# A change to a kernel

A Trainium2 kernel in raw Bass. Each change is traced through the code before it is run; then its result is given, and at the end why.

## The inputs

From the reference program:

~~~python
D_MODEL = 1024
BATCH = 1
SEQ = 256
DEPTH = 2
N_MIXERS = 2
Q_BLOCK = 128
ROPE_THETA = 10000.0
NORM_EPS = 1e-6
DIFF_HEAD_DIM = 64
DIFF_HEADS = D_MODEL // (2 * DIFF_HEAD_DIM)
DIFF_QK_WIDTH = DIFF_HEADS * 2 * DIFF_HEAD_DIM
DIFF_V_DIM = 2 * DIFF_HEAD_DIM
DIFF_V_WIDTH = DIFF_HEADS * DIFF_V_DIM
MLA_NOPE = 128
MLA_ROPE = 64
MLA_QK_DIM = MLA_NOPE + MLA_ROPE
MLA_V = 128
MLA_HEADS = D_MODEL // MLA_V
MLA_Q_LORA = 3 * D_MODEL // 8
MLA_KV_LORA = D_MODEL // 4
MLA_A_WIDTH = MLA_Q_LORA + MLA_KV_LORA + MLA_ROPE
N_GROUPS = 8
EXPERTS_PER_GROUP = 8
N_EXPERTS = N_GROUPS * EXPERTS_PER_GROUP
TOP_K = 2
EXPERT_FF = D_MODEL // 4
DEPTH_2 = 1
HEAD_DIM = 64
N_HEADS_SWA = D_MODEL // (2 * HEAD_DIM)
N_KV_SWA = max(1, N_HEADS_SWA // 4)
N_HEADS_FOX = D_MODEL // (2 * HEAD_DIM)
WINDOW = 128
BLOCK = 128
D_FF = ((8 * D_MODEL // 3 + 127) // 128) * 128
CONV_WIDTH = 3
EPS = 1e-6
NEG = -1e30
Q_A = N_HEADS_SWA * HEAD_DIM
KV_A = N_KV_SWA * HEAD_DIM
F_B = N_HEADS_FOX
def setup_inputs(seed=0):
    out = dict(first_inputs(seed))
    for name, value in second_inputs(seed + 1).items():
        if name != "x":
            out[name + "_2"] = value
    return out
def setup_inputs(seed=0):
    import zlib
    import numpy as np
    out = dict(_drawn_inputs(seed))
    spreads = {}
    factors = {'diff_lambda_k2': 4.106,
     'mla_q_a_norm': 5.603,
     'mla_kv_a_norm': 2.992,
     'mla_q_norm': 7.694,
     'mla_k_norm': 5.313,
     'moe_b_group': 3.882,
     'moe_b_expert': 3.93,
     'b_ada_2': 3.371,
     'g_attn_2': 7.717,
     'b_f_2': 3.42,
     'sinks_2': 170.309,
     'g_mlp_2': 4.803,
     'conv_b_2': 8.0}
    for name, (base, spread) in spreads.items():
        noise = np.random.default_rng([zlib.crc32(name.encode()), seed]).standard_normal(out[name].shape)
        drawn = base * np.exp(spread * noise) if base else spread * noise
        out[name] = __import__('jax').numpy.asarray(drawn.astype(out[name].dtype))
    for name, factor in factors.items():
        out[name] = (out[name] * factor).astype(out[name].dtype)
    return out
~~~

## The kernel

This version passes the check below. Parts that the changes do not touch are left out, as marked.

~~~python
import math
from contextlib import ExitStack
import numpy as np
import concourse.bass as bass
from concourse import mybir
ALU = mybir.AluOpType
ACT = mybir.ActivationFunctionType
F32 = mybir.dt.float32
I32 = mybir.dt.int32
AX = mybir.AxisListType.X
P = 128
S = 256
# ... lines 13 to 37 left out
HEADS = 8
# ... lines 39 to 74 left out
    diagonal, earlier = np.where(k <= q, q - k, FAR), np.where(q + P - k < WINDOW, q + P - k, FAR)
    dist = np.concatenate([diagonal, earlier, diagonal], 1)
    before = (np.arange(P)[:, None] < np.arange(P)[None, :]).astype(np.float32)
# ... lines 78 to 82 left out
def build(nc, t, out):
    with ExitStack() as ctx:
# ... lines 85 to 105 left out
        BC = sb("BC", [P, 10240])
# ... lines 107 to 112 left out
        for name, width in KEPT.items():
            at[name] = konst[:, offset:offset + width]
            offset += width
        ident, ones, before = at["ident"], at["ones"], at["before"]
        later = {}
        for name, width in LATER.items():
# ... lines 119 to 145 left out
        bank = [ctx.enter_context(nc.psum_tensor(f"bank{i}", [P, NB], F32)) for i in range(8)]
# ... lines 147 to 202 left out
        def norm_stage(tile_ready, gain, shift=None, extra=(), late_root=False, half_rows=None):
# ... lines 204 to 235 left out
            def turn(pe, tt):
                if late_root:
                    tile_ready(pe, tt)
                else:
                    pe.wait_ge(*scaled(tt + 1))
                rows = X if late_root else hn
                for c in range(DC):
                    i = nc.tensor.transpose(bank[4 + 2 * tt + c // 4][:, (c % 4) * P:(c % 4 + 1) * P],
                                            rows[:, tt, c:D:DC], ident)
                    if c % 4 == 3:
                        i.then_inc(turned.sem, 1)
# ... lines 247 to 268 left out
            st.square, st.root, st.scale, st.turn, st.evac, st.tile = square, root, scale, turn, evac, tile
# ... lines 270 to 272 left out
        def close_tensor(pe, products, norm):
            products.product(pe, 0)
            norm.turn(pe, 0)
# ... lines 276 to 316 left out
        def close_tensor_short(pe, products, norm, warm=0):
# ... lines 318 to 321 left out
            norm.turn(pe, 0)
# ... lines 323 to 327 left out
        class OutStage:
# ... lines 329 to 336 left out
            def turn_bank(self, tt, g):
                return bank[((2, 3), (5, 7))[tt][g]]
            def turn_heads(self, pe, tt, g, heads_ready):
                heads_ready(pe, tt, g)
                for k in range(4):
                    c = 4 * g + k
                    i = nc.tensor.transpose(self.turn_bank(tt, g)[:, k * P:(k + 1) * P], hn[:, tt, c * P:(c + 1) * P], ident)
                i.then_inc(self.turned.sem, 1)
            def evac_heads(self, eng, tt, g):
                eng.wait_ge(*self.turned(2 * tt + g + 1))
                dst = hT[:, 4 * g:4 * g + 4, tt * P:(tt + 1) * P]
                ps = self.turn_bank(tt, g)[:, :].rearrange("p (c s) -> p c s", c=4)
# ... lines 349 to 440 left out
        def project_stage(name, ready, lhs, blocks, evac, fold=None, sbanks=(0, 1, 2, 3), turn_next=None, parted=None,
                          column=None, second=None, amid=None):
            st = Stage()
            copied = shared("product_copied", TT * len(blocks))
# ... lines 445 to 448 left out
            def tensor(pe):
                for n, (w, parts) in enumerate(blocks):
                    if n >= 2:
                        pe.wait_ge(*copied(2 * (n - 1)))
# ... lines 453 to 492 left out
            def drain(eng):
                for n, (w, parts) in enumerate(blocks):
                    block_ready(eng, n)
                    for tt in range(TT):
                        evac(eng, n, tt, ps(n, tt)[:, 0:w]).then_inc(copied.sem, 1)
                    if fold:
                        fold(eng, n)
            st.tensor, st.drain, st.copied = tensor, drain, copied
# ... lines 501 to 510 left out
                        return a[:, 0:cn * wd].rearrange("p (c n) -> p c n", c=cn)
                    u = plan(view, src[:, c0:c0 + cn, col0 + n0:col0 + n0 + wd])
                    parts.append((u, view, cn, False))
                blocks.append((wd, parts))
            return blocks
        def turn_stage(name, ready, jobs, by=None, fill_ready=None, banks=(4, 5), signal="turn_done"):
            st = Stage()
            fills = jobs if isinstance(jobs[0], list) else [jobs[i:i + 2] for i in range(0, len(jobs), 2)]
            by_scalar = [f % 2 == 1 if by is None else f in by for f in range(len(fills))]
            turned, out_v, out_a = (shared(signal, len(fills)), shared("turn_out_v", by_scalar.count(False)),
                                    shared("turn_out_a", by_scalar.count(True)))
            def left(eng, f):
                (eng.wait_ge(*(out_a if by_scalar[f] else out_v)(by_scalar[0:f + 1].count(by_scalar[f]))))
            def tensor(pe, first=0, last=len(fills)):
                if first == 0:
                    ready(pe)
                for f in range(first, last):
                    if f >= len(banks):
                        left(pe, f - len(banks))
                    if fill_ready:
                        fill_ready(pe, f)
                    for k, (src, w, dst, scale) in enumerate(fills[f]):
                        for tt in range(TT):
                            i = nc.tensor.transpose(bank[banks[f % len(banks)]][0:w, k * S + tt * P:k * S + (tt + 1) * P],
                                                    src(tt), ident)
                    i.then_inc(turned.sem, 1)
            def evac(eng, scalar, first, last):
                for f, fill in enumerate(fills):
                    if by_scalar[f] != scalar or not first <= f < last:
                        continue
                    eng.wait_ge(*turned(f + 1))
                    for k, (src, w, dst, scale) in enumerate(fill):
                        ps = bank[banks[f % len(banks)]][0:w, k * S:(k + 1) * S]
                        if scalar and scale is not None:
                            i = nc.scalar.activation(dst, ps, ACT.Identity, scale=scale)
                        elif scalar:
                            i = nc.scalar.activation(dst, ps, ACT.Copy)
                        elif scale is not None:
                            i = nc.vector.tensor_scalar(dst, ps, scale, None, ALU.mult)
                        else:
                            i = nc.vector.tensor_copy(dst, ps)
                    i.then_inc((out_a if scalar else out_v).sem, 1)
            def vector(dve, first=0, last=len(fills)):
                evac(dve, False, first, last)
            def scalar(act, first=0, last=len(fills)):
                evac(act, True, first, last)
            def done(eng):
                eng.wait_ge(*out_v(by_scalar.count(False)))
                eng.wait_ge(*out_a(by_scalar.count(True)))
            st.tensor, st.vector, st.scalar, st.ready, st.left = tensor, vector, scalar, done, left
            return st
# ... lines 562 to 568 stand in the diff
            outs = 1 if mix else maps
            by_channel = out.by_channel
            scored, masked, maxed = (shared("head_scored", maps * items), shared("head_masked", maps * items),
                                     shared("head_maxed", TT * sink))
            exped, mixed, turned = (shared("head_exped", items), shared("head_mixed", items if mix or by_channel else 0),
                                    shared("head_turned", items))
            copied, summed, stored = (shared("head_copied", items), shared("head_summed", items),
                                      shared("head_stored", items))
            nmax, den, rden, dsink = (stat[:, a:a + 6].rearrange("p (b m) -> p b m", b=3) for a in (16, 24, 32, 40))
            turned_p = turned_in.rearrange("p (b s) -> p b s", b=3)
# ... lines 579 to 585 stand in the diff
                ready(pe)
                def score(i):
                    tt, h, w = place(i)
                    if i >= ahead:
                        pe.wait_ge(*masked(maps * (i - ahead + 1)))
                    if beside:
                        beside.keys_ready(pe, i)
                    if head_turned:
                        head_turned(pe, i)
                    for m in range(maps):
                        pairs = heads[h][0][m]
                        for j, (q, k) in enumerate(pairs):
                            x = nc.tensor.matmul(scores(i, m)[:, 0:w], q(tt), k(0, w), start=(j == 0),
                                                 stop=(j == len(pairs) - 1))
                        x.then_inc(scored.sem, 1)
# ... lines 601 to 611 stand in the diff
                    tt, h, w = place(i)
                    pe.wait_ge(*copied(i + 1))
                    if i >= 1:
                        pe.wait_ge(*stored(i))
                    dv_w = P // outs
                    if by_channel:
                        for j in range(tt + 1):
                            for m in range(outs):
                                x = nc.tensor.matmul(out_bank[m * dv_w:(m + 1) * dv_w, 0:P], heads[h][1](j, m),
                                                     turned_p[:, i % 3, m * w + j * P:m * w + (j + 1) * P],
                                                     start=(j == 0), stop=(j == tt))
                        x.then_inc(summed.sem, 1)
                        return
                    for m in range(outs):
                        for j in range(tt + 1):
                            x = nc.tensor.matmul(out_bank[:, m * dv_w:(m + 1) * dv_w],
                                                 turned_p[:, i % 3, m * w + j * P:m * w + (j + 1) * P], heads[h][1](j, m),
                                                 start=(j == 0), stop=(j == tt))
                    x.then_inc(summed.sem, 1)
                for i in range(ahead):
                    score(i)
                if filler:
# ... lines 634 to 643 stand in the diff
                        last_values.second_tile(pe, i)
                    if filler and i == HEADS - 1:
                        pe.wait_ge(*last_values.copied(TT))
                    if filler and i == HEADS + 2:
                        filler.bank_read(pe)
                    if beside:
                        beside.tensor(pe, i + 1)
                    out.tensor(pe, i, heads_out)
                    sum_v(i)
                out.tensor_end(pe, heads_out)
            def heads_out(eng, tt, g):
                if by_channel:
                    eng.wait_ge(*stored(HEADS * tt + g + 1))
                elif heads_ready:
                    heads_ready(eng, tt, g)
                else:
                    eng.wait_ge(*stored(HEADS * tt + 4 * g + 4))
            def vector(dve):
                def mask(i):
                    tt, h, w = place(i)
                    if i >= 3:
                        dve.wait_ge(*turned(i - 2))
                    for m in range(maps):
                        over_scale = bias(i, m, dve)
                        dve.wait_ge(*scored(maps * i + m + 1))
                        nc.vector.tensor_tensor_reduce(
                            out=SC[:, i % 3, m, 0:w], in0=scores(i, m)[:, 0:w], in1=over_scale, scale=-scale,
                            scalar=3e38, op0=ALU.add, op1=ALU.min, accum_out=nmax[:, i % 3, m:m + 1]).then_inc(masked.sem, 1)
                    if h < sink:
                        dve.wait_ge(*masked(maps * (i + 1)))
                        dv.done(nc.vector.tensor_tensor(nmax[:, i % 3, :], nmax[:, i % 3, :], nsink[:, 2 * h:2 * h + 2],
                                                        ALU.min))
                        nc.vector.tensor_tensor(dsink[:, i % 3, :], nmax[:, i % 3, :], nsink[:, 2 * h:2 * h + 2],
                                                ALU.subtract).then_inc(maxed.sem, 1)
                def weigh(i):
                    tt, h, w = place(i)
                    dve.wait_ge(*exped(i + 1))
                    if h < sink:
                        dv.done(nc.vector.tensor_tensor(den[:, i % 3, :], den[:, i % 3, :], dsink[:, i % 3, :], ALU.add))
                    if i >= 3 and not by_channel:
                        dve.wait_ge(*stored(i - 2))
                    dv.done(nc.vector.reciprocal(rden[:, i % 3, 0:maps], den[:, i % 3, 0:maps]))
                    if by_channel:
                        for m in range(maps):
                            x = nc.vector.tensor_scalar(SC[:, i % 3, m, 0:w], SC[:, i % 3, m, 0:w],
                                                        rden[:, i % 3, m:m + 1], None, ALU.mult)
                        x.then_inc(mixed.sem, 1)
                    if mix:
                        dv.done(nc.vector.scalar_tensor_tensor(out=rden[:, i % 3, 1:2], in0=rden[:, i % 3, 1:2],
                                                               scalar=lam[:, 3:4], in1=den[:, i % 3, 0:1],
                                                               op0=ALU.mult, op1=ALU.mult))
                        nc.vector.scalar_tensor_tensor(out=SC[:, i % 3, 0, 0:w], in0=SC[:, i % 3, 1, 0:w],
                                                       scalar=rden[:, i % 3, 1:2], in1=SC[:, i % 3, 0, 0:w],
                                                       op0=ALU.mult, op1=ALU.add).then_inc(mixed.sem, 1)
                def store(i):
                    tt, h, w = place(i)
                    dve.wait_ge(*summed(i + 1))
                    dst = hn[:, tt, h * P:(h + 1) * P]
                    if by_channel:
                        x = nc.vector.tensor_copy(dst, out_bank[:, 0:P])
                    elif outs == 1:
                        x = nc.vector.tensor_scalar(dst, out_bank[:, 0:P], rden[:, i % 3, 0:1], None, ALU.mult)
                    else:
                        x = nc.vector.tensor_tensor(dst.rearrange("p (m d) -> p m d", m=2),
                                                    out_bank[:, 0:P].rearrange("p (m d) -> p m d", m=2),
                                                    rden[:, i % 3, :].unsqueeze(2).broadcast_to([P, 2, P // 2]), ALU.mult)
                    x.then_inc(stored.sem, 1)
                mask(0)
                if last_turned:
                    last_turned(dve, 0)
                mask(1)
                if last_turned:
                    last_turned(dve, 1)
                weigh(0)
                for i in range(items):
                    if i >= 1:
                        store(i - 1)
                    if by_channel and i + 1 < items:
                        weigh(i + 1)
                    if i + 2 < items:
                        mask(i + 2)
                    if not by_channel and i + 1 < items:
                        weigh(i + 1)
                    if beside:
                        beside.vector(dve, i)
                    out.vector(dve, i)
                store(items - 1)
                out.vector_end(dve)
            def scalar(act):
                def exps(i):
                    tt, h, w = place(i)
                    if h < sink:
                        act.wait_ge(*maxed(sink * tt + h + 1))
                    for m in range(maps):
                        if h >= sink:
                            act.wait_ge(*masked(maps * i + m + 1))
                        x = nc.scalar.activation(SC[:, i % 3, m, 0:w], SC[:, i % 3, m, 0:w], ACT.Exp, scale=-1.0,
                                                 bias=nmax[:, i % 3, m:m + 1], accum_out=den[:, i % 3, m:m + 1])
                    if h < sink:
                        x = nc.scalar.activation(dsink[:, i % 3, :], dsink[:, i % 3, :], ACT.Exp)
                    x.then_inc(exped.sem, 1)
                def copy(i):
                    tt, h, w = place(i)
# ... lines 747 to 758 stand in the diff
                        last_values.copy(act, 1)
                    if filler and i == HEADS:
                        filler.scalar(act)
                    if beside:
                        beside.scalar(act, i)
                    if squares and i >= 1:
                        act.wait_ge(*stored(i))
                        squares(act, i - 1)
                    out.scalar(act, i)
                if squares:
                    act.wait_ge(*stored(items))
                    squares(act, items - 1)
            def done(eng):
                eng.wait_ge(*stored(items))
            st.tensor, st.vector, st.scalar, st.ready, st.masked = tensor, vector, scalar, done, masked
            st.scored = scored
            return st
        n_loaded = [0]
        def start_sync(sp):
            def ld(dst, src, signal=loaded):
                sp.dma_start(dst, src).then_inc(signal.sem, 16)
                if signal is loaded:
                    n_loaded[0] += 16
            x = t["x"][0].rearrange("(t p) d -> p t d", p=P)
            ld(X[:, 0, :], x[:, 0, :], x_in[0])
            view, src = units[0][0:2]
            ld(view(slot(0))[:, 0:2, :], src[:, 0:2, :], first_half_in)
            ld(gains[:, 0, :, :], t["attn_norm"].rearrange("l (p c) -> p l c", c=DC), first)
            ld(view(slot(0))[:, 2:4, :], src[:, 2:4, :], unit_full[0])
            load_unit(sp, 1)
            ld(X[:, 1, :], x[:, 1, :], x_in[1])
            for u in range(2, 4):
                load_unit(sp, u)
            ld(gains[:, 1, :, :], t["ffn_norm"].rearrange("l (p c) -> p l c", c=DC))
            ld(konst[:, P:], t["constants"][:, P:sum(KEPT.values())])
            ld(BC[:, 384:384 + ROT], t["diff_q_norm"][0].partition_broadcast(P))
            ld(BC[:, 448:448 + ROT], t["diff_k_norm"][0].partition_broadcast(P))
            for k, name in enumerate(("q1", "k1", "q2", "k2")):
                ld(BC[:, k * ROT:(k + 1) * ROT], t["diff_lambda_" + name][0].partition_broadcast(P))
            ld(ccol, t["c_2"].rearrange("a (p c) -> p (a c)", c=DC))
            ld(subln, t["diff_subln"].rearrange("a p -> p a"))
            ld(sinks, t["sinks_2"].partition_broadcast(P))
            ld(qk_gain[:, 0, :], t["mla_q_norm"][0, NOPE:MLA_QK].partition_broadcast(P))
            ld(qk_gain[:, 1, :], t["mla_k_norm"][0, NOPE:MLA_QK].partition_broadcast(P))
            ld(mla_gain[:, 0:3], t["mla_q_a_norm"].rearrange("a (p c) -> p (a c)", c=3))
            ld(mla_gain[:, 3:5], t["mla_kv_a_norm"].rearrange("a (p c) -> p (a c)", c=2))
            ld(mla_gain[:, 5:6], t["mla_q_norm"][0:1, 0:NOPE].rearrange("a p -> p a"))
            ld(mla_gain[:, 6:7], t["mla_k_norm"][0:1, 0:NOPE].rearrange("a p -> p a"))
            for layer in range(2):
                ld(router_b[:, layer, 0:GROUPS], t["moe_b_group"][layer].partition_broadcast(P))
                ld(router_b[:, layer, GROUPS:], t["moe_b_expert"][layer].partition_broadcast(P))
# ... lines 810 to 864 left out
        def values_left(eng):
            eng.wait_ge(*p1.copied(2 * len(in_blocks)))
            eng.wait_ge(*last_values.copied(1))
# ... lines 868 to 870 left out
        def square_qk(act, n):
            if n >= 4:
                return
            for tt in range(TT):
                j = 2 * n + tt
                act.wait_ge(*p1.copied(j + 1))
# ... lines 877 to 879 left out
        p1 = project_stage("p1", n1.tile, lambda c, tt: hT[:, c, tt * P:(tt + 1) * P], in_blocks, copy_qkv,
                           square_qk, turn_next=lambda pe: n1.turn(pe, 1), parted=first_half_in, column=n1.column)
# ... lines 882 to 923 left out
        class Conditioning:
            def __init__(self, g, at_bank, spread=DC):
                self.g, self.bank, self.units, self.spread = g, bank[at_bank], [], spread
                self.copied, self.stored = shared("mod_copied", 1), shared("mod_stored", 16)
# ... lines 928 to 958 left out
            def scalar(self, act):
# ... lines 960 to 962 left out
                nc.scalar.activation(modrow[:, :], self.bank[:, :], ACT.Copy).then_inc(self.copied.sem, 1)
                act.wait_ge(*self.copied(1))
                act.dma_start(mod_dram[self.g * UNIT:(self.g + 1) * UNIT].rearrange("(q n) -> q n", q=4),
                              modrow[0:P:32, :]).then_inc(self.stored.sem, 16)
            def bank_read(self, eng):
                eng.wait_ge(*self.copied(1))
# ... lines 969 to 972 left out
        class LastValues:
            def __init__(self):
                src = w_in.rearrange("(p c) n -> p c n", c=DC)
                self.units = [take(RING + EXTRA + 1 + g, self.view, src[:, 4 * g:4 * g + 4, 3072 - NB:3072]) for g in range(2)]
                self.first, self.copied = shared("head_summed", 1), shared("product_copied", TT)
# ... lines 978 to 983 left out
            def first_tile(self, pe):
                pe.wait_ge(*p1.copied(2 * 4))
# ... lines 986 to 995 left out
            def copy(self, act, tt):
                if tt == 0:
                    act.wait_ge(*self.first(1))
                else:
                    act.wait_ge(*done_with(self.units[1]))
                nc.scalar.activation(v_rows[:, tt, NB:D], bank[2][:, :], ACT.Copy,
                                     scale=n1.rstd[:, tt:tt + 1]).then_inc(self.copied.sem, 1)
# ... lines 1003 to 1044 left out
        a1 = attention_stage("a1", a1_ready, [diff_head(h) for h in range(HEADS)], ROT ** -0.5, causal_bias, o1,
                             filler=cond1, mix=True, squares=sub_squares, scores_first=True, head_turned=a1_head_turned,
                             heads_ready=lambda eng, tt, g: eng.wait_ge(*n_out(2 * tt + g + 1)))
        def moe(layer, name, x_ready, x_free, rows_free, slots_free, early, after_norm=None,
# ... lines 1049 to 1146 left out
            def tensor(pe):
# ... lines 1148 to 1155 left out
                nrm.turn(pe, 1)
# ... lines 1157 to 1587 left out
            def sync(sp):
# ... lines 1589 to 1630 left out
                ring_first = list(range(4, 4 + early))
# ... lines 1632 to 1645 left out
                for m in range(4 + early, KEPT_SLOTS):
# ... lines 1647 to 1715 left out
        def latent_scalar(act, k):
            a, b = a_parts[k]
            act.wait_ge(*pa.copied(2 * k + 2))
# ... lines 1719 to 1721 left out
        pa = project_stage("pa", n2.tile, hT_lhs, square_units(t["mla_w_a"][0], A_WIDTH), copy_a, latent_scalar,
                           turn_next=lambda pe: n2.turn(pe, 1), column=n2.column, amid=lambda pe: t3.tensor(pe, 0, 2))
# ... lines 1724 to 1734 left out
        t3 = turn_stage("t3", lambda pe: pe.wait_ge(*pa.copied(2)),
                        [q_turns[0:2], q_turns[2:], kv_turns], by=(),
                        fill_ready=lambda pe, f: pe.wait_ge(*pa.copied(2 if f < 2 else 4)))
# ... lines 1738 to 1764 left out
        def q_left(pe, tt):
            t3.ready(pe)
            pe.wait_ge(*pq.copied(6))
        def last_q_left(pe):
            pe.wait_ge(*pq.copied(8))
# ... lines 1770 to 1780 left out
        def heads_scalar(act, j):
            x, qk, n = l_items[j]
            act.wait_ge(*l_pe(2))
            act.wait_ge(*(pkv if qk else pq).copied(2 * n + 2))
# ... lines 1785 to 1824 left out
                nc.vector.tensor_tensor(t2_[:, :, :, 0:32], rope[:, :, :, 32:64], sn[:, :, :, 0:32], ALU.mult)
                dv.done(nc.vector.tensor_tensor(t2_[:, :, :, 32:64], rope[:, :, :, 0:32], sn[:, :, :, 32:64], ALU.mult))
                dv.done(nc.vector.tensor_tensor(t1_, t1_, t2_, ALU.add))
                if j >= 1:
                    scale_heads(j - 1)
            scale_heads(len(l_items) - 1)
        nopeT = BC[:, 0:16 * S].rearrange("p (h k s) -> p h k s", h=HEADS, k=2)
        peT = BC[:, 16 * S:32 * S].rearrange("p (h k s) -> p h k s", h=HEADS, k=2)
        l_order = [(0, 0), (0, 1), (1, 0), (0, 2), (1, 1), (0, 3), (1, 2), (0, 4), (1, 3), (0, 5), (1, 4), (0, 6), (1, 5), (0, 7),
                   (1, 6), (1, 7)]
        l_jobs = []
        for k, h in l_order:
            x = (q_l, k_l)[k]
            l_jobs.append((lambda tt, x=x, h=h: x[:, tt, h, 0:NOPE], P, nopeT[:, h, k, :], mla_gain[:, 5 + k:6 + k]))
            l_jobs.append((lambda tt, x=x, h=h: x[:, tt, h, NOPE:], ROT, peT[0:ROT, h, k, :], None))
        def l_normed(pe, f):
            k, h = l_order[f]
            pe.wait_ge(*l_qk(4 * k + h // L_HEADS + 1))
        t4 = turn_stage("t4", lambda pe: None, l_jobs, by=[f for f, (k, h) in enumerate(l_order) if k == 0 or h < 2],
                        fill_ready=l_normed, banks=(4, 5, 6, 7))
        K5, Q7, K6, K7 = (l_order.index(kh) for kh in ((1, 5), (0, 7), (1, 6), (1, 7)))
        def latents_tensor(pe):
            t4.tensor(pe, 0, 4)
            pe.wait_ge(*pkv.copied(8))
            cond2.tensor(pe, 4, 6)
            t4.tensor(pe, 4, 6)
            cond2.tensor(pe, 6, 8)
            t4.tensor(pe, 6)
        def latent_head_turned(pe, i):
            if i < HEADS:
                t4.left(pe, l_order.index((0, i)))
                t4.left(pe, l_order.index((1, i)))
            if i == 2:
                t4.left(pe, Q7)
                t4.left(pe, K5)
            if i == 3:
                t4.left(pe, K6)
            if i == HEADS - 1:
                cond2.bank_read(pe)
        def last_keys_turned(dve, k):
            t4.vector(dve, (K6, K7)[k], (K6, K7)[k] + 1)
        def rotary_zero_gpsimd(pool):
            m1.ready(pool, 1)
            pool.wait_ge(*n2.rooted(TT))
            nc.gpsimd.memset(BC[ROT:P, 16 * S:32 * S], 0.0).then_inc(pe_zeroed.sem, 1)
        def latents_ready(pe):
            pe.wait_ge(*pe_zeroed(1))
        def latent_head(h):
            pairs = [(lambda tt, x=x: x[:, h, 0, tt * P:(tt + 1) * P], lambda k0, k1, x=x: x[:, h, 1, k0:k1])
                     for x in (nopeT, peT)]
            return [pairs], lambda kt, m: v_l[:, kt, h, :]
# ... lines 1876 to 1882 stand in the diff
        first_half_2, second_half_2 = scored_by(a2, 1, HEADS + 3), scored_by(a2, 1, 2 * HEADS - 1)
        m2 = moe(1, "m2", o2.ready, a2.ready, rows_turned,
                 [(0, first_half_2), (2, first_half_2), (1, second_half_2), (3, second_half_2)], 8, lambda pool: conditioning_gpsimd(pool),
                 lambda dve: conditioning_vector(dve))
        m2_units = (m2_base, m2_base + 3 * E)
        mod_in, mod_ready = sem("mod_in"), sem("mod_ready")
        b_cols = stat[:, 256:288].rearrange("p (k c) -> p k c", k=4)
        MOD = (0, 1, 3, 4)
        def load_columns(pool, k):
            m = MOD[k]
            pool.dma_start(modc[:, k, :], mod_dram[m * D:(m + 1) * D].rearrange("(p c) -> p c", c=DC)
                           ).then_inc(mod_in.sem, 16)
            pool.dma_start(b_cols[:, k, :], t["b_ada_2"][m * D:(m + 1) * D].rearrange("(p c) -> p c", c=DC)
                           ).then_inc(mod_in.sem, 16)
        def conditioning_gpsimd(pool):
            cond1.ready(pool)
            cond2.ready(pool)
            for k in range(3):
                load_columns(pool, k)
        def scale_column(k):
            dv.done(nc.vector.tensor_scalar(modc[:, 2 * k + 1, :], modc[:, 2 * k + 1, :], 1.0, None, ALU.add))
            return nc.vector.tensor_tensor(modc[:, 2 * k + 1, :], modc[:, 2 * k + 1, :], gains2[:, k, :], ALU.mult)
        def conditioning_vector(dve):
            dve.wait_ge(*mod_in(16 * 6))
            dv.done(nc.vector.tensor_tensor(modc[:, 0:3, :], modc[:, 0:3, :], b_cols[:, 0:3, :], ALU.add))
            scale_column(0).then_inc(mod_ready.sem, 1)
            dve.wait_ge(*mod_ready(1))
        def last_column_gpsimd(pool):
            cond3.ready(pool)
            load_columns(pool, 3)
        def last_column_vector(dve):
            dve.wait_ge(*mod_in(16 * 8))
            dv.done(nc.vector.tensor_tensor(modc[:, 3, :], modc[:, 3, :], b_cols[:, 3, :], ALU.add))
            scale_column(1).then_inc(mod_ready.sem, 1)
        n3 = norm_stage(m2.ready, modc[:, 1, :], shift=modc[:, 0, :], extra=[(mod_ready, 1)], half_rows=m2.half_rows)
        z = A[:, 0:TT * HYB_IN].rearrange("p (t n) -> p t n", t=TT)
        QA, KA, VA, QB, KB, VB, FB = 0, 512, 640, 768, 1280, 1792, 2304
        in_src = t["w_in_2"].rearrange("(p c) n -> p c n", c=DC)
        def wide_unit(a):
            return a.rearrange("p (c n) -> p c n", c=DC)
        def z_unit(col):
            return plan(wide_unit, in_src[:, :, col:col + 2 * P])
        z_blocks = square_units(t["w_in_2"], 264, col0=VB + 2 * P)
        kv_unit = z_unit(KA)
        z_blocks.append((P, [(kv_unit, lambda a: wide_unit(a)[:, :, P:], DC, True)]))
        z_at = (VB + 2 * P, VA)
        def copy_z(eng, n, tt, ps):
            return nc.scalar.activation(z[:, tt, z_at[n]:z_at[n] + ps.shape[1]], ps, ACT.Copy)
        pz = project_stage("pz", n3.tile, hT_lhs, z_blocks, copy_z, turn_next=lambda pe: n3.turn(pe, 1),
                           column=n3.column, sbanks=(2, 3, 0, 1))
# ... lines 1933 to 1938 left out
        class SplitValues:
            def __init__(self):
                self.unit = z_unit(VB)
                self.first, self.copied = shared("head_summed", 1), shared("product_copied", TT)
# ... lines 1943 to 1958 left out
            def copy(self, act, tt):
                if tt == 0:
                    act.wait_ge(*self.first(1))
                else:
                    act.wait_ge(*done_with(self.unit))
                nc.scalar.activation(z[:, tt, VB:VB + 2 * P], self.at(tt), ACT.Copy).then_inc(self.copied.sem, 1)
# ... lines 1965 to 1979 left out
        def channels_tensor(pe):
            for f in range(5):
                if f < 4:
                    pe.wait_ge(*pz.copied(2 if f < 2 else 4))
# ... lines 1984 to 1991 left out
        class ForgetKeys:
            def tensor(self, pe, i):
# ... lines 1994 to 2002 left out
                elif i == HEADS:
                    pe.wait_ge(*split_values.copied(TT))
            def scalar(self, act, i):
                if i == 0:
                    channels_evac(act, 5)
                if i == HEADS - 2:
                    split_values.copy(act, 1)
# ... lines 2010 to 2017 left out
        forget_keys = ForgetKeys()
        def channels_evac(eng, f):
            eng.wait_ge(*done_with(turned_units[f]))
            ps = channel_bank(f)
            copy = (lambda dst, src: nc.scalar.activation(dst, src, ACT.Copy)) if f % 2 else nc.vector.tensor_copy
            pairs = ps[:, :].rearrange("p (j s) -> p j s", j=2)
            if f == 0:
                for kv in range(2):
                    for side in range(2):
                        i = copy(kT[side * ROT:(side + 1) * ROT, kv, :], ps[kv * ROT:(kv + 1) * ROT, 0:S])
            elif f <= 4:
                i = copy(qT[:, 2 * (f - 1):2 * f, :], pairs)
            else:
                i = copy(kT[:, 2 * (f - 4):2 * (f - 4) + 2, :], pairs)
# ... lines 2032 to 2048 left out
        def forget_vector(dve):
            dve.wait_ge(*pz.copied(2))
# ... lines 2051 to 2092 left out
        def z_ready(pe):
            pe.wait_ge(*pz.copied(4))
            pe.wait_ge(*split_values.copied(1))
# ... lines 2096 to 2101 left out
                a, b = m * ROT, (m + 1) * ROT
                return [(lambda tt: qT[a:b, h, tt * P:(tt + 1) * P], lambda k_a, k_b: kT[a:b, k0, k_a:k_b])]
            def values(kt, m):
                at_col = VA + ROT * k0 if h < SWA_PAIRS else VB + P * (h - SWA_PAIRS) + ROT * m
                return z[:, kt, at_col:at_col + ROT]
            return [part(0), part(1)], values
        bias_ready = sem("bias_ready")
        pT3 = BC[:, 14 * S:20 * S]
        hbias = [a.rearrange("p (m s) -> p m s", m=2) for a in (BC[:, 20 * S:22 * S], pT[:, 0:2 * S], BC[:, 22 * S:24 * S])]
        def bias_gpsimd(pool):
            pool.wait_ge(*table3(32))
            for i in range(TT * HEADS):
                tt, h = i // HEADS, i % HEADS
                if i == SWA_PAIRS:
                    pool.wait_ge(*fx_out(16))
                if i >= 3:
                    pool.wait_ge(*a3.masked(2 * i - 4))
                for m in range(2):
                    b = hbias[i % 3][:, m, 0:P * (tt + 1)]
                    if h < SWA_PAIRS:
                        slope = ROT ** 0.5 * 2.0 ** (-8.0 * (2 * h + m + 1) / HEADS)
                        nc.gpsimd.tensor_scalar(b, dist[:, P * tt:P * tt + P * (tt + 1)], -slope, None,
                                                ALU.mult).then_inc(bias_ready.sem, 1)
                        continue
                    head = 2 * (h - SWA_PAIRS) + m
                    po.done(nc.gpsimd.tensor_scalar(b, fk[:, head, 0:P * (tt + 1)], -1.0, f_sum[:, tt, head:head + 1],
                                                    ALU.mult, ALU.add))
                    own = b[:, P * tt:P * (tt + 1)]
                    nc.gpsimd.tensor_tensor(own, own, at["causal"][:, P:S], ALU.add).then_inc(bias_ready.sem, 1)
        def bias3(i, m, dve):
            dve.wait_ge(*bias_ready(2 * i + m + 1))
            return hbias[i % 3][:, m, 0:P * (i // HEADS + 1)]
        gate_in = [sem("gate1_in"), sem("gate2_in")]
        gate_rows = [BC[:, 6144:6144 + D], A[:, 5632:5632 + D]]
        gate_bias = [BC[:, 7168:7168 + D], BC[:, 6144:6144 + D]]
        scratch = [(pT[:, 0:NB], A[:, 7568:7568 + NB]), (BC[:, 7168:7168 + NB], BC[:, 7680:7680 + NB])]
        g_fin = A[:, 0:D]
        fin_in = sem("fin_in")
        def gate_gpsimd(pool, k):
            m = (2, 5)[k]
            pool.dma_start(gate_rows[k], mod_dram[m * D:(m + 1) * D].partition_broadcast(P)).then_inc(gate_in[k].sem, 16)
            pool.dma_start(gate_bias[k], t["b_ada_2"][m * D:(m + 1) * D].partition_broadcast(P)).then_inc(gate_in[k].sem, 16)
        def gate_vector(dve, k):
            dve.wait_ge(*gate_in[k](32))
            dv.done(nc.vector.tensor_tensor(gate_rows[k], gate_rows[k], gate_bias[k], ALU.add))
        def gated(k):
            def add(tt, n, ps):
                xs = X[:, tt, n * NB:(n + 1) * NB]
                product = scratch[k][n]
                dv.done(nc.vector.tensor_tensor(product, ps, gate_rows[k][:, n * NB:(n + 1) * NB], ALU.mult))
                return nc.vector.tensor_tensor(xs, xs, product, ALU.add)
# ... lines 2153 to 2159 stand in the diff
        up_src = t["w_up_2"].rearrange("(p c) n -> p c n", c=DC)
        down_src = t["w_down_2"].rearrange("(c p) n -> p c n", p=P)
        up_units = [[plan(lambda a: a.rearrange("p (c n) -> p c n", c=DC), up_src[:, :, c0 + j * 256:c0 + (j + 1) * 256])
                     for c0 in (DFF, 0)] for j in range(PAIRS)]
        down_units = [plan(lambda a: a.rearrange("p (c n) -> p c n", c=2), down_src[:, 2 * j:2 * j + 2, :])
                      for j in range(PAIRS)]
        hidT3 = BC[:, 0:FB_ * S].rearrange("p (b s) -> p b s", b=FB_)
        cw3 = BC[:, 5632:5632 + 4 * 2 * FB_].rearrange("p (k b) -> p k b", k=4)
        cw_rows = BC[0:2 * FB_, 9728:9728 + 4 * P].rearrange("p (k c) -> p k c", k=4)
        cw_in, cw_turned3, cw_out = sem("cw_in"), sem("cw_turned3"), shared("copied_by_vector", 1)
        raw = A[:, 2048:4096].rearrange("p (j h n) -> p j h n", j=2, h=2)
        yv = A[:, 4096:5120].rearrange("p (h b s) -> p h b s", h=2, b=2)
        ev = A[:, 5120:5632].rearrange("p (b s) -> p b s", b=2)
        up_copied, raw_used, g_conv, g_silu, hid3 = (sem("up_copied"), sem("raw_used"), sem("g_conv"), sem("g_silu"),
                                                    sem("hid3"))
        up_part, up_added = shared("gathered", 6 * (PAIRS - 1)), shared("tokens_v", 4 * (PAIRS - 1))
        up_third = shared("sum_rs", PAIRS - 1)
        up_formed = shared("sum_formed", 3 * (PAIRS - 1) + 1)
        token_sums = [hn[:, k // 2, k % 2 * NB:(k % 2 + 1) * NB].rearrange("p (c s) -> p c s", c=4) for k in range(4)]
        up_sums = [[spare_slots[:, k // 4, k % 4 * NB:(k % 4 + 1) * NB].rearrange("p (c f) -> p c f", c=4) for k in range(6)],
                   [a.rearrange("p (c f) -> p c f", c=4)
                    for a in (spare_slots[:, 1, 1024:1536], spare_slots[:, 1, 1536:2048], BC[:, 8192:8704], BC[:, 8704:9216],
                              A[:, 1024:1536], A[:, 1536:2048])]]
        up_thirds = [BC[:, a:a + 2 * NB].rearrange("p (h c f) -> p h c f", h=2, c=4) for a in (7168, 9216)]
        def two_rows(a):
            return a.rearrange("p (h s) -> p h s", h=2)
        flat_gtab = gtab[:, :, :, :, :].rearrange("p a b t d -> p (a b t d)")
        first_kept = [two_rows(flat_gtab[:, 0:S]), two_rows(flat_gtab[:, S:2 * S])]
        sum_u2, sum_u4, sum_u3 = two_rows(modrow[:, 0:S]), two_rows(modrow[:, S:2 * S]), two_rows(A[:, 6656:6656 + S])
        down_done, out_added = sem("down_done"), sem("out_added")
        down_formed = shared("sum_formed", PAIRS)
        weight_sums = [a.rearrange("p (k n) -> p k n", k=4) for a in (BC[:, 8192:10240], A[:, 2048:4096])]
        hidden_sums = pT[:, 0:2 * 3 * P].rearrange("p (b k s) -> p b k s", b=2, k=3)
        last_sums = A[:, 6912:6912 + 2 * P].rearrange("p (b s) -> p b s", b=2)
        part_sums = A[:, 7568:7568 + NB]
        P1, P2, P3, P4, P5, P6, P7 = (bank[b] for b in (5, 6, 0, 1, 2, 3, 4))
        def hidden_part(j, tt, c):
            return hidT3[:, 2 * j + c, tt * P:(tt + 1) * P]
        def weight_part(j, c, n):
            return units[down_units[j]][0](slot(down_units[j]))[:, c, n * NB:(n + 1) * NB]
        def form_sums(dve, j):
            unit_here(dve, down_units[j])
            dve.wait_ge(*hid3(j + 1))
            if j >= 2:
                dve.wait_ge(*down_done(j))
            t1s, t2s, t3s, t4s = (weight_sums[j % 2][:, k, :] for k in range(4))
            s1, s2, s3 = (hidden_sums[:, j % 2, k, :] for k in range(3))
            b11, b12, b21, b22 = (weight_part(j, c, n) for c in range(2) for n in range(2))
            a11, a12, a21, a22 = (hidden_part(j, tt, c) for tt in range(2) for c in range(2))
            nc.vector.tensor_tensor(t1s, b12, b11, ALU.subtract)
# ... lines 2210 to 2265 left out
        def mlp_tensor(pe):
# ... lines 2267 to 2279 left out
            for n in range(2):
# ... lines 2281 to 2283 left out
                for b in range(2):
                    if n == 1 and b == 1:
                        n4.turn(pe, 1)
# ... lines 2287 to 2558 left out
        def _(act):
# ... lines 2560 to 2565 left out
            last_values.copy(act, 0)
# ... lines 2567 to 2585 left out
            split_values.copy(act, 0)
# ... lines 2587 to 2623 left out
        def _(pe):
# ... lines 2625 to 2629 left out
            n1.turn(pe, 0)
# ... lines 2631 to 2675 left out
~~~

## The check

Each version is built for the chip and then run in the instruction-level simulator with its race detector on. The run must end, and the outputs must be finite and agree with the reference within bounds. A version can fail by a data race, a semaphore race, a deadlock, NaN or inf, wrong values, a read of memory that it has not written, or a refusal by the build. The simulator fills memory that was never written with NaN and refuses most reads of bytes that still belong to an earlier tile. The race detector takes semaphore waits and drains, with what follows from them, as order. Queue order serves between TensorE's matmuls and transposes, except in the row-tile case below; on another engine it does not order a compute instruction's write after an earlier compute instruction's read, whatever the distance. It also counts as data races, when nothing orders them, two engines on one PSUM bank and 32-partition quadrant, reads included; two matmuls from different row tiles of one tiling mode into one bank and quadrant; and two Pool instructions in which different Q7 cores both read or both write the same 16 partitions, the cores being counted from each operand's start partition. A wait on an engine's compute instruction covers its earlier compute instructions. Most reads of SBUF or PSUM bytes last written under another tensor's name are refused, padding included.

## Change 1, to the kernel above

~~~diff
--- before.py
+++ after.py
@@ -562,7 +562,7 @@
         SC = BC[:, 8192:8192 + 6 * S].rearrange("p (b m s) -> p b m s", b=3, m=2)
         def attention_stage(name, ready, heads, scale, bias, out, filler=None, mix=False, sink=0, squares=None,
                             turned_in=pT, heads_ready=None, beside=None, scores_first=False,
-                            head_turned=None, last_turned=None):
+                            head_turned=None, last_turned=None, turn_ahead=False):
             st = Stage()
             items = TT * HEADS
             maps = len(heads[0][0])
@@ -579,7 +579,10 @@
             def place(i):
                 return i // HEADS, i % HEADS, P * (i // HEADS + 1)
             ahead = 3 if maps == 1 else 2
-            turn_bank, out_bank = bank[4], bank[6]
+            out_bank = bank[6]
+            early = 1 if turn_ahead else 0
+            def turn_bank(i):
+                return bank[(2 if i < HEADS else 7) if turn_ahead and i % 2 else 4]
             def scores(i, m):
                 return bank[(0, 1, 5)[i % 3] if maps == 1 else ((0, 1), (5, 7))[i % 2][m]]
             def tensor(pe):
@@ -601,11 +604,11 @@
                 def turn(i):
                     tt, h, w = place(i)
                     pe.wait_ge(*(mixed if mix or by_channel else exped)(i + 1))
-                    if i >= 1:
-                        pe.wait_ge(*copied(i))
+                    if i >= 1 + early:
+                        pe.wait_ge(*copied(i - early))
                     for m in range(outs):
                         for j in range(tt + 1):
-                            x = nc.tensor.transpose(turn_bank[:, m * w + j * P:m * w + (j + 1) * P],
+                            x = nc.tensor.transpose(turn_bank(i)[:, m * w + j * P:m * w + (j + 1) * P],
                                                     SC[:, i % 3, m, j * P:(j + 1) * P], ident)
                     x.then_inc(turned.sem, 1)
                 def sum_v(i):
@@ -634,10 +637,13 @@
                     filler.tensor(pe, DC - 1, DC)
                 if beside:
                     beside.tensor(pe, 0)
+                if turn_ahead:
+                    turn(0)
                 for i in range(items):
                     if scores_first and i + ahead < items:
                         score(i + ahead)
-                    turn(i)
+                    if i + early < items:
+                        turn(i + early)
                     if not scores_first and i + ahead < items:
                         score(i + ahead)
                     if filler and i < HEADS - 1:
@@ -747,12 +753,15 @@
                     act.wait_ge(*turned(i + 1))
                     if i >= 3:
                         act.wait_ge(*summed(i - 2))
-                    nc.scalar.activation(turned_p[:, i % 3, 0:outs * w], turn_bank[:, 0:outs * w],
+                    nc.scalar.activation(turned_p[:, i % 3, 0:outs * w], turn_bank(i)[:, 0:outs * w],
                                          ACT.Copy).then_inc(copied.sem, 1)
                 exps(0)
                 exps(1)
+                if turn_ahead:
+                    copy(0)
                 for i in range(items):
-                    copy(i)
+                    if i + early < items:
+                        copy(i + early)
                     if i + 2 < items:
                         exps(i + 2)
                     if filler and i == HEADS - 2:
@@ -1876,7 +1885,8 @@
         cond2.plan(5)
         o2 = OutStage(square_units(t["mla_w_out"][0], D, order="(c p)"), add_x)
         a2 = attention_stage("a2", latents_ready, [latent_head(h) for h in range(HEADS)], MLA_QK ** -0.5, causal_bias, o2,
-                             head_turned=latent_head_turned, last_turned=last_keys_turned)
+                             head_turned=latent_head_turned, last_turned=last_keys_turned,
+                             turn_ahead=True)
         m2_base = len(units)
         def rows_turned(eng):
             t4.ready(eng)
@@ -2153,7 +2163,7 @@
             return add
         o3 = OutStage(square_units(t["w_out_2"], D, order="(c p)"), gated(0), by_channel=True)
         a3 = attention_stage("a3", z_ready, [head_pair(h) for h in range(HEADS)], ROT ** -0.5, bias3, o3, sink=SWA_PAIRS,
-                             turned_in=pT3, beside=forget_keys)
+                             turned_in=pT3, beside=forget_keys, scores_first=True)
         n4 = norm_stage(o3.ready, modc[:, 3, :], shift=modc[:, 2, :], extra=[(mod_ready, 2)])
         FB_ = DFF // P
         PAIRS = FB_ // 2
~~~

### Trace

1. Hunks in order.
 - Signature: new `turn_ahead=False`.
 - `turn_bank` becomes a function: bank 4, or for odd items with `turn_ahead` bank 2 (i < 8) or bank 7. `early` is 0 or 1.
 - `turn(i)`: waits `copied(i - early)` from item `1 + early`.
 - PE loop: `turn(0)` goes ahead of the loop, `turn(i + early)` inside it.
 - ACT: `copy` reads `turn_bank(i)`; `copy(0)` is ahead, then `copy(i + early)`.
 - a2 passes `turn_ahead=True`; a3 passes `scores_first=True`.

2. Default path. For a1 and a3, `turn_ahead` is False, so the index expression yields 4 for every i and `early` is 0. `turn`, `copy` and their waits are then the old ones.

3. a2 parameters. `latent_head` returns one pair list, so maps=1, ahead=3 and outs=1. Score banks are 0, 1, 5 by i%3, and `out_bank` is 6. The widest transpose is 256 fp32 columns, 1 KiB of a 2 KiB bank. Target PSUM and source SBUF are legal for a PE transpose and an ACT read.

4. First trips of a2.
 - PE: scores 0, 1, 2; `turn(0)` on exped(1) into bank 4.
 - PE loop 0: `turn(1)` on exped(2) into bank 2, no copied wait; `score(3)` on masked(1); `sum_v(0)` on copied(1).
 - PE loop 1: `turn(2)` on exped(3) and copied(1), bank 4 again after copy(0).
 - ACT: exps 0, 1, copy(0) on turned(1). Loop 0: copy(1) on turned(2), exps(2) on masked(3).
 - DVE: mask 0, K6, mask 1, K7, weigh(0), mask 2, weigh 1; next store(0) on summed(1), and mask 3 on turned(1).
 No circle: exps(1) needs only mask(1), and exps(2) needs scored(3), issued before the loop.

5. Middle trip, i=6. `turn(7)` needs exped(8), that is exps(7) in ACT loop 5. That needs mask(7) in DVE loop 5, which needs scored(8) (PE loop 4), turned(5) and, by queue position, store(4) on summed(5) (PE loop 4). All precede PE loop 6. `turn(7)` also waits copied(6), so copy(5), the last reader of bank 2, is done.
 Last trip: at i=14 `turn(15)` goes to bank 7; at i=15 neither engine turns or copies, and `sum_v(15)` waits copied(16), which is reached. Sixteen increments each on turned and copied, as before.

6. Buffers around the earlier turn. copy(i) writes `turned_p` slot i%3 after summed(i-2), so sum_v(i-3) has read it. For copy(7) in ACT loop 6 that is summed(5), already issued. SC slot i%3 is rewritten by mask(i) after turned(i-2), meaning turn(i-3). Both waits are indexed by item, not by trip, so the shift does not loosen them.

7. Are banks 4, 6 and 7 free of t4's last fills? With `banks=(4, 5, 6, 7)`, fills 12 to 15 are K5, Q7, K6, K7 in banks 4, 5, 6, 7. score(2) waits Q7 and K5 before `turn(0)` touches bank 4. score(3) in loop 0 waits K6 before `sum_v(0)` touches bank 6. score(7) waits fill 15 through `l_order.index((1, i))`, in PE loop 4; bank 7 is first turned into by item 9 in loop 8. Closed.

8. Is bank 2 free at `turn(1)`? The projections may have used it, and `latents_tensor` waits `pkv.copied(8)`. The remaining candidate is cond2: its `bank_read` comes only at score(7), in loop 4, and its bank number is in an omitted line. Should it be bank 2, the reader is `cond2.scalar`, an ACT copy. a2 has no filler and no beside, so its printed ACT loop never calls that copy. After a2.scalar it would leave score(7) waiting for ever in the passing code. It therefore appears to sit before exps(0), apart from the omitted body of `out.scalar`. `turn(1)` waits exped(2), which covers earlier ACT instructions, so a copy before exps(0) is ordered.

9. Does o2 collide in bank 2? `OutStage.turn_bank(0, 0)` is bank 2, and its calling trip is omitted. In a1, last_values holds bank 2: its second tile is copied at ACT loop 6, and PE waits `last_values.copied(TT)` at i=7 just before `out.tensor`. The same class likely has its first use at trip 7 or later in a2 too. In a2, trip 7, copy(7) is the last attention reader of bank 2, and sum_v(7), which waits copied(8), comes after `out.tensor`. But `turn(8)` in this trip waits exped(9), and ACT loop 6 issues copy(7) before exps(8). So the copy has ended before `out.tensor(7)`.

10. Does o2 collide in bank 7? `turn_bank(1, 1)` needs heads 12 to 15, so `heads_out` waits stored(16), which follows copy(15) through summed(16). In a1, banks 5 and 7 hold scores through item 15, so in-loop products for tile 0 cannot live there. A tile-1 product placed in bank 7 at trip 15, before sum_v(15), would be exposed; the deciding lines are left out, though tile 1's channels are not complete then.

11. a3 order. Trip i now runs score(i+2), then turn(i). Score waits masked(2(i+1)), which is item i. For i=0, mask(0) needs only score(0). For i=5, mask(5) is in DVE loop 3, behind store(2) and turned(3), all earlier. Banks (0,1) or (5,7) are rewritten only after item i's masks. score(17) never occurs.

12. Could `beside.keys_ready` now wait for work behind turn(i)? ACT `beside.scalar(i)` stands after exps(i+2), which needs score(i+2) itself. A dependence of score(i+2) on it would have deadlocked before the change, so only trips up to i-1 can be needed, and these need turn(i-1) at most. On DVE, `beside.vector(i)` follows mask(i+2), with the same argument. f=5, copied at ACT trip 0, serves item 4, scored at PE trip 2.

13. Did score(2) lean on mixed(1) for qT? Items 2 and 3 read qT[2:4], fill f=2, a DVE copy; masked(2) covers DVE's earlier work. kT's SWA part is f=0, also DVE. f=3 is an ACT copy for items 4 and 5; score(4) follows turn(1), whose mixed(2) follows exped(2). The body of `keys_ready` is omitted, but these orders stand if the early evacuations precede a3 on their engines.

14. Weighing. No circle or loosened slot wait appears in either stage. The riskiest new access is item 7's transpose and copy in bank 2 beside o2's head turns; `turn(8)` waiting exped(9), behind copy(7) on ACT, closes it. The residual risk lies in the omitted OutStage schedule and in unseen loads tied to scored counts. The forecast is a pass.

Verdict before the run: it passes the check (chance of passing: 84 in 100).

### Result

The version passed the check. It also gave the right result on a Trainium2 chip.

## Why change 1 passed

A near version failed with a data race:

~~~text
PsumBankConflict: PSUM bank conflict (core 0): PE WRITE(bank7) and the earlier DVE READ(bank7) both use PSUM bank 7, partitions 0-31, and nothing orders them: the earlier instruction is DVE instruction #671 and engine PE is only synchronized with DVE instructions through #669.
Prior Instruction I-4895 : DVE TensorCopy out=[dt.float32@BC_set+7936:[[10240, 64], [1, 256]]] in=[dt.float32@bank7_set+256:[[512, 64], [1, 256]]]  update:S[turn_out_v]++1
[cut]
~~~

From that version to this one:

~~~diff
--- before.py
+++ after.py
@@ -580,6 +580,8 @@
                 return i // HEADS, i % HEADS, P * (i // HEADS + 1)
             ahead = 3 if maps == 1 else 2
-            turn_banks, out_bank = (bank[4], bank[7] if turn_ahead else bank[4]), bank[6]
+            out_bank = bank[6]
             early = 1 if turn_ahead else 0
+            def turn_bank(i):
+                return bank[(2 if i < HEADS else 7) if turn_ahead and i % 2 else 4]
             def scores(i, m):
                 return bank[(0, 1, 5)[i % 3] if maps == 1 else ((0, 1), (5, 7))[i % 2][m]]
@@ -607,5 +609,5 @@
                     for m in range(outs):
                         for j in range(tt + 1):
-                            x = nc.tensor.transpose(turn_banks[i % 2][:, m * w + j * P:m * w + (j + 1) * P],
+                            x = nc.tensor.transpose(turn_bank(i)[:, m * w + j * P:m * w + (j + 1) * P],
                                                     SC[:, i % 3, m, j * P:(j + 1) * P], ident)
                     x.then_inc(turned.sem, 1)
@@ -752,5 +754,5 @@
                     if i >= 3:
                         act.wait_ge(*summed(i - 2))
-                    nc.scalar.activation(turned_p[:, i % 3, 0:outs * w], turn_banks[i % 2][:, 0:outs * w],
+                    nc.scalar.activation(turned_p[:, i % 3, 0:outs * w], turn_bank(i)[:, 0:outs * w],
                                          ACT.Copy).then_inc(copied.sem, 1)
                 exps(0)
~~~

The easiest break was the second transpose of a2, issued ahead of the loop's first value product. `turn(1)` has no `copied` wait and depends on `exped(2)`, which reaches DVE only through mask(1).

On DVE, `last_turned(dve, 1)` comes after `mask(1)`. It evacuates K7, fill 15 of t4, from bank 7, because `banks=(4, 5, 6, 7)`. The near version took `bank[7]` for odd items, so `turn(1)` could overwrite K7 while DVE still read it.

The message fits. Its read has `update:S[turn_out_v]++1` and writes `BC_set+7936`. That is 4096 + 15 × 256, the `peT` block of h=7, k=1, on 64 partitions. PE was synchronized only through #669, likely mask(1), with K7's two evacuations, a scaled `tensor_scalar` and a `tensor_copy`, as the next two instructions. The writer is not named; `turn(1)` is likely.

Here `bank[(2 if i < HEADS else 7) if turn_ahead and i % 2 else 4]` keeps items 1 to 7 off bank 7. Item 9 is the first there, transposed in PE loop 8. score(7), in loop 4, has already waited through `t4.left(pe, l_order.index((1, i)))`. The message's rule of one PSUM bank and shared partitions decides, and the Trainium skill's PSUM page states the same hazard for the hardware.

The trace in hindsight. The forecast was right. Step 7 decided it: fill 15 in bank 7, waited for by score(7) in loop 4, against item 9 in loop 8; the near run confirms that this was the live hazard.

Step 11 is false in "mask(0) needs only score(0)": through `bias3` it also waits for `bias_ready(1)` and `bias_ready(2)`. Those come from Pool and need no a3 transpose, so the conclusion stands.

Steps 8, 9, 10 and 12 rested partly on left-out lines: cond2's bank and the place of its copy, the `OutStage` schedule, and `keys_ready`. The pass settles their doubts about bank conflicts and waits in the simulator; the chip run shows a right result there. Step 14 ranked bank 2 beside o2 as riskiest, while bank 7 beside K7 is the one shown to fail.

To carry over. When a transpose is moved one item ahead into a second PSUM bank, find the last reader of that bank from the previous stage, and check that a wait on PE before the first write covers that reader and not merely an earlier instruction on the reader's engine.
